# Start-up of the first projection: loading the first norm's gains, splitting the first weight slab, and the order of the opening transposes

A Trainium2 kernel in raw Bass, reviewed for correctness before it was run.

## The reference

~~~python
import math
import jax, jax.numpy as jnp
from jax import lax
import numpy as np
D_MODEL = 1024
BATCH = 1
SEQ = 512
DEPTH = 2
N_A = DEPTH // 2
N_B = DEPTH - N_A
CONV_WIDTH = 3
N_HEADS = 8
HEAD_DIM = 64
V_DIM = 2 * HEAD_DIM
D_FF = 4 * D_MODEL
Q_BLOCK = 128
EPS = 1e-6
NEG_INF = -1e30
kernel_name = "yoco_shortconv_diffattn_trunk"
def rms_norm(x, g):
    xf = x.astype(jnp.float32)
    y = xf * lax.rsqrt(jnp.mean(xf * xf, axis=-1, keepdims=True) + EPS)
    return (y * g.astype(jnp.float32)).astype(x.dtype)
def lambda_init_fn(layer_idx):
    return 0.8 - 0.6 * math.exp(-0.3 * layer_idx)
def short_conv_mixer(h, w_in, conv_w, w_out):
    bcv = h @ w_in
    b_gate, c_gate, v = jnp.split(bcv, 3, axis=-1)
    u = c_gate * v
    u = lax.conv_general_dilated(
        u, conv_w[:, None, :].astype(u.dtype),
        window_strides=(1,), padding=[(CONV_WIDTH - 1, 0)],
        dimension_numbers=("NWC", "WIO", "NWC"),
        feature_group_count=D_MODEL)
    return (b_gate * u) @ w_out
def squared_relu_mlp(h, w_up, w_down):
    a = jax.nn.relu(h @ w_up)
    return (a * a) @ w_down
def shared_kv(x, kv_norm, w_kv, k_norm):
    b, s, _ = x.shape
    kv = rms_norm(x, kv_norm) @ w_kv
    k = kv[..., :N_HEADS * 2 * HEAD_DIM].reshape(b, s, N_HEADS, 2, HEAD_DIM)
    k = rms_norm(k, k_norm)
    v = kv[..., N_HEADS * 2 * HEAD_DIM:].reshape(b, s, N_HEADS, V_DIM)
    return k, v
def diff_attention(h, k, v, w_q, q_norm, lq1, lk1, lq2, lk2, sub_norm, w_o, lam_init):
    b, s, _ = h.shape
    q = (h @ w_q).reshape(b, s, N_HEADS, 2, HEAD_DIM)
    q = rms_norm(q, q_norm)
    lam = (jnp.exp(jnp.sum(lq1.astype(jnp.float32) * lk1.astype(jnp.float32)))
           - jnp.exp(jnp.sum(lq2.astype(jnp.float32) * lk2.astype(jnp.float32)))
           + lam_init)
    scale = HEAD_DIM ** -0.5
    outs = []
    for i in range(s // Q_BLOCK):
        q_end = (i + 1) * Q_BLOCK
        qb = q[:, i * Q_BLOCK:q_end]
        kb = k[:, :q_end]
        vb = v[:, :q_end]
        sc = jnp.einsum('bqhcd,bkhcd->bhcqk', qb, kb,
                        preferred_element_type=jnp.float32) * scale
        q_pos = i * Q_BLOCK + jnp.arange(Q_BLOCK)
        k_pos = jnp.arange(q_end)
        causal = k_pos[None, :] <= q_pos[:, None]
        p = jax.nn.softmax(jnp.where(causal, sc, NEG_INF), axis=-1)
        a = p[:, :, 0] - lam * p[:, :, 1]
        outs.append(jnp.einsum('bhqk,bkhe->bqhe', a.astype(vb.dtype), vb))
    o = jnp.concatenate(outs, axis=1)
    o = rms_norm(o, sub_norm) * (1.0 - lam_init)
    return o.reshape(b, s, N_HEADS * V_DIM) @ w_o
def setup_inputs(seed: int = 0) -> dict:
    key = jax.random.key(seed)
    ks = jax.random.split(key, 24)
    f32 = jnp.float32
    def nrm(k, shape, scale):
        return jax.random.normal(k, shape, f32) * scale
    def gain(k, shape):
        return 1.0 + 0.02 * jax.random.normal(k, shape, f32)
    D = D_MODEL
    return {
        "x": jax.random.normal(ks[0], (BATCH, SEQ, D), f32),
        "a_norm": gain(ks[1], (N_A, D)),
        "a_w_in": nrm(ks[2], (N_A, D, 3 * D), D ** -0.5),
        "a_conv": nrm(ks[3], (N_A, CONV_WIDTH, D), CONV_WIDTH ** -0.5),
        "a_w_out": nrm(ks[4], (N_A, D, D), D ** -0.5),
        "kv_norm": gain(ks[5], (D,)),
        "w_kv": nrm(ks[6], (D, N_HEADS * 2 * HEAD_DIM + N_HEADS * V_DIM), D ** -0.5),
        "k_norm": gain(ks[7], (HEAD_DIM,)),
        "b_norm": gain(ks[8], (N_B, D)),
        "w_q": nrm(ks[9], (N_B, D, N_HEADS * 2 * HEAD_DIM), D ** -0.5),
        "q_norm": gain(ks[10], (N_B, HEAD_DIM)),
        "lam_q1": nrm(ks[11], (N_B, HEAD_DIM), 0.1),
        "lam_k1": nrm(ks[12], (N_B, HEAD_DIM), 0.1),
        "lam_q2": nrm(ks[13], (N_B, HEAD_DIM), 0.1),
        "lam_k2": nrm(ks[14], (N_B, HEAD_DIM), 0.1),
        "sub_norm": gain(ks[15], (N_B, V_DIM)),
        "w_o": nrm(ks[16], (N_B, N_HEADS * V_DIM, D), (N_HEADS * V_DIM) ** -0.5),
        "mlp_norm": gain(ks[17], (DEPTH, D)),
        "w_up": nrm(ks[18], (DEPTH, D, D_FF), D ** -0.5),
        "w_down": nrm(ks[19], (DEPTH, D_FF, D), D_FF ** -0.5),
    }
def reference(x, a_norm, a_w_in, a_conv, a_w_out, kv_norm, w_kv, k_norm,
              b_norm, w_q, q_norm, lam_q1, lam_k1, lam_q2, lam_k2, sub_norm,
              w_o, mlp_norm, w_up, w_down):
    k_sh = None
    v_sh = None
    for l in range(DEPTH):
        if l < N_A:
            x = x + short_conv_mixer(rms_norm(x, a_norm[l]), a_w_in[l],
                                     a_conv[l], a_w_out[l])
        else:
            j = l - N_A
            x = x + diff_attention(rms_norm(x, b_norm[j]), k_sh, v_sh, w_q[j],
                                   q_norm[j], lam_q1[j], lam_k1[j], lam_q2[j],
                                   lam_k2[j], sub_norm[j], w_o[j],
                                   lambda_init_fn(l))
        x = x + squared_relu_mlp(rms_norm(x, mlp_norm[l]), w_up[l], w_down[l])
        if l == N_A - 1:
            k_sh, v_sh = shared_kv(x, kv_norm, w_kv, k_norm)
    return x
_drawn_inputs = setup_inputs
def setup_inputs(seed=0):
    import zlib
    import numpy as np
    out = dict(_drawn_inputs(seed))
    spreads = {}
    factors = {'kv_norm': 6.849,
     'k_norm': 8.0,
     'b_norm': 8.0,
     'q_norm': 8.0,
     'lam_k1': 3.357,
     'lam_q2': 3.85,
     'lam_k2': 5.641,
     'sub_norm': 8.0,
     'mlp_norm': 2.83}
    for name, (base, spread) in spreads.items():
        noise = np.random.default_rng([zlib.crc32(name.encode()), seed]).standard_normal(out[name].shape)
        drawn = base * np.exp(spread * noise) if base else spread * noise
        out[name] = __import__('jax').numpy.asarray(drawn.astype(out[name].dtype))
    for name, factor in factors.items():
        out[name] = (out[name] * factor).astype(out[name].dtype)
    return out
~~~

## The kernel before

This version passed the check below.

Parts that the change does not touch are left out, as marked.

~~~python
import math
from contextlib import ExitStack
import concourse.bass as bass
from concourse import mybir
F32 = mybir.dt.float32
F32R = mybir.dt.float32r
BF16 = mybir.dt.bfloat16
ALU = mybir.AluOpType
ACT = mybir.ActivationFunctionType
AX_X = mybir.AxisListType.X
P = 128
T = 512
TB = T // P
D = 1024
KC = D // P
NQ = 4
H = 8
HD = 64
EPS = 1e-6
NEG = -1e30
LAM_INIT = 0.8 - 0.6 * math.exp(-0.3 * 1)
SLAB = 1024
N_PAR = 12
RAW = 2
RING = 4
AHEAD = 2
ACC = 4
BC, STAT = 6, 7
B_AT, B_O, B_T, B_Q = 4, 5, 6, 7
KV_BANKS = 6
Q_BANK = (4, 5, 0, 1, B_Q, B_Q, B_Q, B_Q)
QT_BANK = (B_T, B_O, B_T, B_O, B_T, B_T, B_T, B_T)
STEPS = 4 * H
WO_FILL = {(3, 1): (0,), (3, 2): (1,), (4, 1): (2,), (5, 1): (3,), (6, 1): (4,), (7, 1): (5,)}
WO_EARLY = {(2, 3): 0, (3, 3): 1, (4, 2): 2, (5, 2): 3}
K_T_AFTER = 7
X_BANK = (4, 5, 6, 7, 2, 3, 4, 5)
WO_BANK = (B_Q, 1, 2, 3, 0, 1, 2, 3)
WO_SPLITS = ((4, 5), (), (6,), (7,), (), (), (8,), (), (9,))
N_IN, N_OUT = 24, 8
PRODUCTS = 7
PER_Q = 8 + 2 * PRODUCTS
S_IN = 0
S_OUT = S_IN + N_IN
S_MLP0 = S_OUT + N_OUT
S_KV = S_MLP0 + NQ * PER_Q
S_Q = S_KV + 16
S_WO = S_Q + H
S_MLP1 = S_WO + 8
BASE = (S_MLP0, S_MLP1)
U_IN, U_OUT, U_KV, U_WO = 0, 24, 32, 48
U_UP = (32, 56)
# ... lines 53 to 68 left out
RA, RB, RC = (4, 5), (6, 7), (2, 3)
CHAIN = (RA, RC, RB, RA, RB, RA, RA)
FRESH = (True, True, True, False, False, False, False)
C_PART = ((0, 0), (0, 0), (1, 1), (0, 1), (0, 1), (1, 1), (1, 0))
ADDED = (0, 5, 1, 2, 3, 4, 6)
def added(q, p, tb):
    return 14 * q + 2 * ADDED[p] + tb + 1
KK = (2, 3, 0, 1)
KCH = (4, 5, 6, 7, 0, 1, 2, 3)
T_BANK = (6, 7, 6, 7, 4, 5, 6, 7)
def build(nc, x, a_norm, a_w_in, a_conv, a_w_out, kv_norm, w_kv, k_norm, b_norm, w_q, q_norm,
          lam_q1, lam_k1, lam_q2, lam_k2, sub_norm, w_o, mlp_norm, w_up, w_down, out):
    with ExitStack() as ctx:
        def sb(name, shape, dt=F32):
            return ctx.enter_context(nc.sbuf_tensor(name, shape, dt))
        def sem(name):
            return ctx.enter_context(nc.semaphore(name))
# ... lines 86 to 88 left out
        with nc.sbuf_tensor("ah", [P, 16, T], F32R) as ah:
# ... lines 90 to 92 left out
        a_raw = sb("a_raw", [P, KC, T])
        w_raw = sb("w_raw", [P, RAW, SLAB])
        w_hi = sb("w_hi", [P, RING, SLAB], F32R)
        w_lo = sb("w_lo", [P, RING, SLAB], F32R)
        rB = sb("rB", [P, T])
        work = sb("work", [P, 4096])
        sqsum = work[:, 3584:4096]
        ident = sb("ident", [P, P])
        identb = sb("identb", [P, P], BF16)
        maskb = sb("maskb", [P, P], BF16)
        ones2 = sb("ones2", [P, 2])
        mhalf = sb("mhalf", [P, 32])
        gains = sb("gains", [P, 5, KC])
        conv = sb("conv", [P, 3, KC])
        hg = sb("hg", [P, 3])
        hgs = sb("hgs", [P, 3])
        lamv = sb("lamv", [P, 4, HD])
        lamp = sb("lamp", [P, HD])
        lams = sb("lams", [P, 8])
        nms = sb("nms", [P, 4, TB])
        rcol = sb("rcol", [P, 4, TB])
        r2 = sb("r2", [P, TB])
        xsum = sb("xsum", [P, TB])
        qsum = sb("qsum", [P, 2, 8])
        qms = sb("qms", [P, 8, 8])
        qpw = sb("qpw", [P, 8, 8])
        k_ms = sb("k_ms", [P, 2, 32])
        k_rs = sb("k_rs", [P, 2, 32])
        osum = sb("osum", [P, TB])
        oeps = sb("oeps", [P, TB])
        oms = sb("oms", [P, TB])
        ors = sb("ors", [P, TB])
        nmax = sb("nmax", [P, 2, 2])
        rsum = sb("rsum", [P, 2, TB, 2])
        rinv = sb("rinv", [P, 2, 2])
        ps = ctx.enter_context(nc.psum_tensor("ps", [P, 8, T], F32))
        g_a, g_m0, g_m1, g_kv, g_b = range(5)
        mix = [work[:, i * T:(i + 1) * T] for i in range(7)]
        U0 = 2 * T
        sqb = [work[:, 6 * T - 1024 + i * T:6 * T - 1024 + (i + 1) * T] for i in range(2)]
        p_buf = [kv[:, 2 * i:2 * i + 2, :] for i in range(2)]
        a_buf = [kv[:, 4 + i, :] for i in range(2)]
        a_T = [work[:, (6 + i) * T:(7 + i) * T] for i in range(2)]
        q_raw = [kv[:, c, :] for c in (6, 7, 4, 5, 6, 7, 6, 7)]
        q_sq = [work[:, i * T:(i + 1) * T] for i in range(2)]
        q_nrm = [work[:, (4 + i) * T:(5 + i) * T] for i in range(2)]
        t_raw = kv[:, 8:16, :].rearrange("p (s a) c -> p s (a c)", a=2)
        q11, q21, q12, q22 = [b_raw[:, 2 * i:2 * i + 2, :] for i in range(4)]
        t1, t2 = t_raw[:, 0:2, :], t_raw[:, 2:4, :]
        b_src = [q11, q21, t1, t2, q22, q12, q11]
        a_11, a_12, a_21, a_22 = [a_raw[:, 4 * k:4 * k + 4, t * 256:(t + 1) * 256] for t, k in ((0, 0), (0, 1), (1, 0), (1, 1))]
        s_1, s_2, s_3 = [work[:, (2 + 2 * i) * T:(4 + 2 * i) * T].rearrange("p (k t) -> p k t", t=256) for i in range(3)]
        a_src = [a_11, a_12, s_1, s_2, s_1, s_3, a_22]
        a_op = [[[h[:, half, 2 * b:2 * b + 2, :].rearrange("p a (k t) -> p (a k) t", t=256) for half in range(2)] for b in range(4)]
                for h in (h1, h2)]
        v_all = kv[:, 8:16, :].rearrange("p a b -> p (a b)").rearrange("p (t f) -> p t f", t=TB)
        x_tok = kv[:, 0:8, :].rearrange("p a b -> p (a b)").rearrange("p (t f) -> p t f", t=TB)
        k_tok = [[kv[:, 4 * g:4 * g + 4, t * P:(t + 1) * P] for t in range(TB)] for g in range(2)]
        k_sq = [work[:, i * T:(i + 1) * T] for i in range(2)]
        r_up = mix[0:2]
        o_sb, o_sq = work[:, 2 * T:3 * T], work[:, 3 * T:4 * T]
        h_of = [h2, h1, h2, h2, h1, h2, h1]
        s_x = [sem(f"s_x{c2}") for c2 in range(KC // 2)]
        s_w0 = sem("s_w0")
        s_w0hi = sem("s_w0hi")
        s_w0lo = sem("s_w0lo")
        s_gain_a = sem("s_gain_a")
        s_conv = sem("s_conv")
        s_par = sem("s_par")
        s_raw = [sem(f"s_raw{i}") for i in range(RAW)]
        s_whi = sem("s_whi")
        s_wlo = sem("s_wlo")
        s_used = sem("s_used")
        s_acc = sem("s_acc")
        s_zero = sem("s_zero")
        s_cst = sem("s_cst")
        s_xt = sem("s_xt")
        s_xa = sem("s_xa")
        s_hi = sem("s_hi")
        s_lo = sem("s_lo")
        s_sq = sem("s_sq")
        s_add = sem("s_add")
        s_xsum = sem("s_xsum")
        s_nst = sem("s_nst")
        s_nms = sem("s_nms")
        s_nrc = sem("s_nrc")
        s_nbc = sem("s_nbc")
        s_rB = sem("s_rB")
        s_mix = sem("s_mix")
# ... lines 182 to 225 left out
        s_out = sem("s_out")
        win_d = a_w_in.rearrange("l (k p) c -> p (l k) c", p=P)
        wout_d = a_w_out.rearrange("l (k p) c -> p (l k) c", p=P)
        wkv_d = w_kv.rearrange("(k p) c -> p k c", p=P)
# ... lines 230 to 237 left out
        def _(sp):
            def load(n, src):
                if n >= RAW:
                    sp.wait_ge(s_wlo, entry(NQ - 1, 7 + n - S_KV) if S_KV <= n < S_KV + RAW else n - RAW + 1)
                dst = w_raw[:, n % RAW, :].rearrange("p (k c) -> p k c", k=src.shape[1])
                sp.dma_start(dst, src).then_inc(s_raw[n % RAW], 16)
            def load_up(q, j):
                if j >= 2:
                    sp.wait_ge(s_wlo, entry(q, j - 1))
                elif q % NQ:
                    sp.wait_ge(s_wlo, entry(q - 1, 7 + j))
                else:
                    sp.wait_ge(s_wlo, entry(q, j) - 1)
                n, c0 = raw_up(q, j), q % NQ * D + j * P
                sp.dma_start(w_raw[:, n % RAW, :].rearrange("p (k c) -> p k c", k=KC),
                             up_d[q // NQ][:, :, c0:c0 + P]).then_inc(s_raw[n % RAW], 16)
            def load_down(q, part):
                if q % NQ:
                    sp.wait_ge(s_wlo, entry(q - 1, (22, 12, 20, 18)[part]))
                k0, n0 = q % NQ * KC + 4 * (part % 2), T * (part // 2)
                for i in range(2):
                    sp.dma_start(b_raw[:, 2 * part + i, :].rearrange("p (k c) -> p k c", k=2),
                                 dn_d[q // NQ][:, k0 + 2 * i:k0 + 2 * i + 2, n0:n0 + T]).then_inc(s_b[part], 16)
            def mlp(layer):
                for q in range(layer * NQ, layer * NQ + NQ):
                    load_up(q, 0)
                    load_up(q, 1)
                    if q % NQ:
                        for part in (1, 3, 2, 0):
                            load_down(q, part)
                    for j in range(2, 8):
                        load_up(q, j)
            def small(dst, src):
                sp.dma_start(dst, src).then_inc(s_par, 16)
            def cols(w, c):
                return w[:, :, c * P:(c + 1) * P]
            def load_x(c2):
                two = slice(c2 * 2 * P, (c2 + 1) * 2 * P)
                sp.dma_start(x_tok[:, :, two], x_d[:, :, two]).then_inc(s_x[c2], 16)
            load_x(0)
            sp.dma_start(w_raw[:, 0, 0:4 * P].rearrange("p (k c) -> p k c", k=4),
                         win_d[:, 0:4, KC * P:(KC + 1) * P]).then_inc(s_w0, 16)
            load_x(1)
            sp.dma_start(w_raw[:, 0, 4 * P:8 * P].rearrange("p (k c) -> p k c", k=4),
                         win_d[:, 4:8, KC * P:(KC + 1) * P]).then_inc(s_raw[0], 16)
            load_x(2)
            load_x(3)
            for j in range(KC):
                for i, part in enumerate((1, 2, 0)):
                    if j or i:
                        load(S_IN + 3 * j + i, cols(win_d, part * KC + j))
                    if j == 0 and i == 2:
                        with nc.allow_non_contiguous_dma(reason="conv taps: one float a feature"):
                            sp.dma_start(conv[:, :, :], a_conv.rearrange("l w (k p) -> p (l w) k", p=P)).then_inc(s_conv, 16)
                if j == 2:
                    with nc.allow_non_contiguous_dma(reason="gains: one float a feature"):
                        small(gains[:, g_m0:g_m1 + 1, :], mlp_norm.rearrange("l (k p) -> p l k", p=P))
                        small(gains[:, g_kv, :], kv_norm.rearrange("(k p) -> p k", p=P))
                        small(gains[:, g_b, :], b_norm.rearrange("l (k p) -> p (l k)", p=P))
                if j == 4:
                    with nc.allow_non_contiguous_dma(reason="gains: one float a feature"):
                        for c in range(2):
                            small(hg[c * HD:(c + 1) * HD, 0:1], q_norm.rearrange("l d -> d l"))
# ... lines 301 to 317 left out
            for m in range(KC):
                if m == 6:
                    sp.wait_ge(s_S, STEPS)
                    for part in (0, 2, 3, 1):
                        load_down(NQ, part)
                load(S_WO + m, cols(wo_d, m))
            mlp(1)
            for p in (4, 5, 1, 6):
                half, nh = C_PART[p]
                for tb in range(2):
                    t = 2 * half + tb
                    sp.wait_ge(s_dv, added(2 * NQ - 1, p, tb))
                    sp.dma_start(out_d[:, t, nh * T:(nh + 1) * T], x_tok[:, t, nh * T:(nh + 1) * T]).then_inc(s_out, 16)
            sp.wait_ge(s_out, 16 * KC)
        @block.gpsimd
        def _(pool):
            nc.gpsimd.memset(ident[:], 0.0).then_inc(s_zero, 1)
            nc.gpsimd.memset(maskb[:], 0.0).then_inc(s_zero, 1)
            pool.wait_ge(s_zero, 2)
            nc.gpsimd.affine_select(out=ident[:], in_=ident[:], compare_op=ALU.not_equal, fill=1.0, base=0,
                                    pattern=[[-1, P]], channel_multiplier=1).then_inc(s_zero, 1)
            nc.gpsimd.affine_select(out=maskb[:], in_=maskb[:], compare_op=ALU.is_ge, fill=NEG, base=0,
# ... lines 340 to 377 left out
            norm(NORM_M1)
        @block.tensor
        def _(pe):
            def wait_slab(n):
# ... lines 382 to 385 left out
            def product(bank, n, src, ks, wait_chunk=None):
                s = slot(n)
                for k in ks:
                    if wait_chunk is not None:
                        wait_chunk(k)
                    for i, (w, half) in enumerate(((w_hi, 0), (w_hi, 1), (w_lo, 0))):
                        last = nc.tensor.matmul(ps[:, bank, :], w[:, s, k * P:(k + 1) * P], src(half, k),
                                                start=(k == 0 and i == 0), stop=(k == KC - 1 and i == 2))
                return last
# ... lines 395 to 402 left out
            def norm_sums(i):
                pe.wait_ge(s_add, 8 * i)
                for t in range(TB):
                    last = nc.tensor.matmul(ps[:, STAT, 2 * t:2 * t + 2], sqsum[:, t * P:(t + 1) * P], ones2[:],
                                            start=True, stop=True)
                last.then_inc(s_nst, 1)
            def spread(bank, col, done):
                for t in range(TB):
                    last = nc.tensor.matmul(ps[:, bank, t * P:(t + 1) * P], col(t), ident[:], start=True, stop=True)
                last.then_inc(done, 1)
            def norm_spread(i):
                pe.wait_ge(s_nrc, i + 1)
                spread(BC, lambda t: rcol[:, i, t:t + 1].to_broadcast([P, P]), s_nbc)
            def transpose_x(c):
                pe.wait_ge(s_x[c // 2], 16)
                if c >= 6:
                    pe.wait_ge(s_xa, c - 5)
                    pe.wait_ge(s_lo, c - 5)
                for t in range(TB):
                    last = nc.tensor.transpose(ps[:, X_BANK[c], t * P:(t + 1) * P], x_tok[:, t, c * P:(c + 1) * P], ident[:])
                last.then_inc(s_xt, 1)
            def first_slab(k):
                if k == 0:
                    pe.wait_ge(s_w0lo, 1)
                if k == 4:
                    wait_slab(S_IN)
                return product(0, S_IN, operand(I_A), (k,), chunks_of(I_A))
            pe.wait_ge(s_zero, 5)
            pe.wait_ge(s_cst, 2)
            for _ in range(8):
                nc.tensor.matmul(ps[:, 0, 0:P], ident[:], ident[:], start=True, stop=True)
            for c in range(4):
                transpose_x(c)
            first_slab(0)
            for c in range(4, 6):
                transpose_x(c)
            for k in range(1, 3):
                first_slab(k)
            for c in range(6, KC):
                transpose_x(c)
            for k in range(3, KC):
                last = first_slab(k)
            last.then_inc(s_used, 1)
            for n in range(1, N_IN):
                if n in (2, 3):
                    pe.wait_ge(s_xa, n + 1)
                if n == 3:
                    pe.wait_ge(s_xa, 5)
                    norm_spread(NORM_A)
                dense(S_IN + n, U_IN + n, I_A)
            for m in range(KC):
                dense(S_OUT + m, U_OUT + m, I_Z, m == 0)
            def tokens_T(m):
                if m >= 2:
                    pe.wait_ge(s_fc, m - 1)
                for t in range(TB):
                    last = nc.tensor.transpose(ps[:, RA[m % 2], t * P:(t + 1) * P], xT[:, m, t * P:(t + 1) * P], ident[:])
                last.then_inc(s_fT, 1)
            def delta_T(i):
                c = KCH[i]
                if i == 0:
                    pe.wait_ge(s_dv, added(NQ - 1, 5, 1))
# ... lines 465 to 468 left out
                for t in range(TB):
                    last = nc.tensor.transpose(ps[:, T_BANK[i], t * P:(t + 1) * P], x_tok[:, t, c * P:(c + 1) * P], ident[:])
                last.then_inc(s_dT, 1)
            def up_unit(q, j):
# ... lines 473 to 482 left out
                for k in range(KC):
                    if v == first:
                        pe.wait_ge(s_lo, 8 * inp + k + 1)
                    for i, (w, half) in enumerate(((w_hi, 0), (w_hi, 1), (w_lo, 0))):
                        last = nc.tensor.matmul(ps[:, v % 4, :], w[:, s_, k * P:(k + 1) * P], h_of[inp][:, half, k, :],
                                                start=(k == 0 and i == 0), stop=(k == KC - 1 and i == 2))
                last.then_inc(s_used, 1)
            def down_product(q, p, amid=None):
# ... lines 491 to 493 left out
                for tb in range(2):
# ... lines 495 to 508 left out
                    for k in range(4):
                        s_ = slot(entry(q, 8 + 2 * p + k // 2))
                        cols = slice((k % 2) * T, (k % 2 + 1) * T)
                        for i, (half, w) in enumerate(((0, w_hi), (0, w_lo), (1, w_hi))):
                            last = nc.tensor.matmul(ps[:, CHAIN[p][tb], :], op[half][:, k, tb * P:(tb + 1) * P], w[:, s_, cols],
                                                    start=(FRESH[p] and k == 0 and i == 0), stop=(k == 3 and i == 2),
                                                    skip_group_check=not FRESH[p])
# ... lines 516 to 597 left out
            def queries_T(u):
# ... lines 599 to 607 left out
                for hh in range(4):
                    last = nc.tensor.transpose(ps[:, QT_BANK[u], hh * P:(hh + 1) * P],
                                               q_nrm[u % 2][:, hh * P:(hh + 1) * P], ident[:])
                last.then_inc(s_qT, 1)
            def scores(m):
# ... lines 613 to 621 left out
                for j, (qh, kh) in enumerate(((0, 0), (0, 1), (1, 0))):
                    for c in range(2):
                        rows = slice(c * HD, (c + 1) * HD)
                        nc.tensor.matmul(ps[:, 2 * b + c, 0:kw], h2[rows, qh, h, i * P:(i + 1) * P],
                                         ah[rows, 8 * kh + h, 0:kw], start=(j == 0), stop=False)
                for c in range(2):
                    last = nc.tensor.matmul(ps[:, 2 * b + c, i * P:(i + 1) * P], identb[:], maskb[:], start=False, stop=True)
                last.then_inc(s_S, 1)
            def weights_T(n):
# ... lines 631 to 633 left out
                for j in range(n % 4 + 1):
                    last = nc.tensor.transpose(ps[:, B_AT, j * P:(j + 1) * P], a_buf[n % 2][:, j * P:(j + 1) * P], ident[:])
                last.then_inc(s_T, 1)
            def values(n):
# ... lines 638 to 641 left out
                for j in range(i + 1):
                    last = nc.tensor.matmul(ps[:, B_O, i * P:(i + 1) * P], a_T[n % 2][:, j * P:(j + 1) * P],
                                            v_all[:, j, h * P:(h + 1) * P], start=(j == 0), stop=(j == i))
                last.then_inc(s_pv, 1)
            def out_T(h):
# ... lines 647 to 651 left out
                for i in range(TB):
                    last = nc.tensor.transpose(ps[:, B_T, i * P:(i + 1) * P], o_sb[:, i * P:(i + 1) * P], ident[:])
                last.then_inc(s_oT, 1)
            def project_out(m, ks):
# ... lines 656 to 687 left out
                    out_T(h - 1)
                weights_T(n)
            pe.wait_ge(s_exp, 2 * STEPS)
            project_out(1, range(5, 6))
            project_out(2, range(0, 2))
            values(STEPS - 1)
            project_out(2, range(2, 6))
            project_out(3, range(0, 6))
            for m in range(ACC):
                project_out(m, range(6, 7))
            out_T(H - 1)
            for m in range(ACC):
                project_out(m, range(7, 8)).then_inc(s_used, 1)
            for m in range(ACC, KC):
                if m > ACC:
                    wait_acc(U_WO + m)
                wait_slab(S_WO + m)
                product(WO_BANK[m], S_WO + m, operand(I_O), range(KC)).then_inc(s_used, 1)
            mlp(1)
        @block.scalar
        def _(act):
            with nc.allow_non_contiguous_dma(reason="gains: one float a feature"):
                act.dma_start(gains[:, g_a, :], a_norm.rearrange("l (k p) -> p (l k)", p=P)).then_inc(s_gain_a, 16)
            def split(n):
                act.wait_ge(s_raw[n % RAW], 16 * (raw(n) // RAW + 1))
                if n >= RING:
                    act.wait_ge(s_used, used(n - RING))
                nc.scalar.activation(w_hi[:, slot(n), :], w_raw[:, n % RAW, :], ACT.Copy).then_inc(s_whi, 1)
            def chunk_hi(i, m, g):
                nc.scalar.activation(h_of[i][:, 0, m, :], xT[:, m, :], ACT.Copy, scale=gains[:, g, m:m + 1]).then_inc(s_hi, 1)
            def square(i, m, c):
                if 8 * (i - 1) + m >= 2:
                    act.wait_ge(s_add, 8 * (i - 1) + m - 1)
                nc.scalar.activation(sqb[m % 2], xT[:, c, :], ACT.Square).then_inc(s_sq, 1)
            def row_scales(count):
                act.wait_ge(s_nbc, count)
                nc.scalar.activation(rB[:], ps[:, BC, :], ACT.Copy).then_inc(s_rB, 1)
            def x_hi(c):
                act.wait_ge(s_xt, c + 1)
                nc.scalar.activation(h2[:, 0, c, :], ps[:, X_BANK[c], :], ACT.Copy, scale=gains[:, g_a, c:c + 1]).then_inc(s_hi, 1)
            def x_copy(c):
                act.wait_ge(s_lo, c + 1)
                nc.scalar.activation(xT[:, c, :], ps[:, X_BANK[c], :], ACT.Copy).then_inc(s_xa, 1)
            act.wait_ge(s_cst, 1)
            nc.scalar.activation(rsum[:, 0, 0, :], ones2[:], ACT.Copy)
            act.wait_ge(s_gain_a, 16)
            x_hi(0)
            act.wait_ge(s_w0, 16)
            nc.scalar.activation(w_hi[:, 0, 0:4 * P], w_raw[:, 0, 0:4 * P], ACT.Copy).then_inc(s_w0hi, 1)
            x_hi(1)
            act.wait_ge(s_raw[0], 16)
            nc.scalar.activation(w_hi[:, 0, 4 * P:8 * P], w_raw[:, 0, 4 * P:8 * P], ACT.Copy).then_inc(s_whi, 1)
            x_hi(2)
            x_hi(3)
            x_copy(0)
            x_copy(1)
            for c in range(4, KC):
                x_hi(c)
            split(1)
            split(2)
            def row_sum(t):
                nc.scalar.activation(a_raw[:, 2 * t:2 * t + 2, :].rearrange("p a b -> p (a b)"), x_tok[:, t, :], ACT.Square,
                                     accum_out=xsum[:, t:t + 1]).then_inc(s_xsum, 1)
            for c in (4, 5, 2, 3):
                x_copy(c)
            for c2 in range(KC // 2):
                act.wait_ge(s_x[c2], 16)
            for t in range(3):
                row_sum(t)
            split(3)
# ... lines 758 to 760 left out
            for n in range(N_IN):
# ... lines 762 to 765 left out
                if n % 3 == 2:
                    j = n // 3
                    act.wait_ge(s_mix, 9 * (j + 1))
                    nc.scalar.activation(h1[:, 0, j, :], mix[5 + j % 2], ACT.Copy).then_inc(s_hi, 1)
            for m in range(KC):
                split(S_OUT + m + AHEAD)
# ... lines 772 to 776 left out
            def hi(q, e):
                if e < 8:
                    n = raw_up(q, e)
                    act.wait_ge(s_raw[n % RAW], 16 * (n // RAW + 1))
                    src = w_raw[:, n % RAW, :]
                else:
                    p, i = divmod(e - 8, 2)
# ... lines 784 to 788 left out
                act.wait_ge(s_used, used(entry(q, e) - RING))
                nc.scalar.activation(w_hi[:, slot(entry(q, e)), :], src, ACT.Copy).then_inc(s_whi, 1)
            def copy_x(m):
                act.wait_ge(s_fT, m + 1)
                nc.scalar.activation(x_tok[:, :, m * P:(m + 1) * P], ps[:, RA[m % 2], :].rearrange("p (t c) -> p t c", t=TB),
                                     ACT.Copy).then_inc(s_fc, 1)
            def squared(q, j):
                act.wait_ge(s_up, 8 * q + j + 1)
# ... lines 797 to 799 left out
            def a_hi(q, p, ks=slice(0, 4)):
# ... lines 801 to 805 left out
                else:
                    act.wait_ge(s_asq, 8 * q + (4 if p == 0 else 8 if p == 6 else 4 + ks.stop))
                nc.scalar.activation(a_op[q // NQ][(PRODUCTS * q + p) % 4][0][:, ks, :], a_src[p][:, ks, :], ACT.Copy).then_inc(s_xhi, 1)
            def mlp(layer, at_end):
                for q in range(layer * NQ, layer * NQ + NQ):
# ... lines 811 to 869 left out
            for n in range(16):
# ... lines 871 to 885 left out
                if n > K_T_AFTER:
# ... lines 887 to 889 left out
                    act.wait_ge(s_kT, h + 1)
                    nc.scalar.activation(ah[:, h, :], ps[:, BC + h % 2, :], ACT.Copy, scale=hgs[:, 1:2]).then_inc(s_khi, 1)
            def take_q(u):
                if u in (3, 7):
# ... lines 894 to 896 left out
                if u >= 4:
                    act.wait_ge(s_qn, (1, 2, 5, 6)[u - 4])
                nc.scalar.activation(q_raw[u], ps[:, Q_BANK[u], :], ACT.Copy).then_inc(s_qsq, 1)
                if u >= 2:
                    act.wait_ge(s_qst, u - 1)
# ... lines 902 to 920 left out
            def evacuate(n):
# ... lines 922 to 924 left out
                kw = (n % 4 + 1) * P
                nc.scalar.activation(a_T[n % 2][:, 0:kw], ps[:, B_AT, 0:kw], ACT.Copy).then_inc(s_ev, 1)
            def copy_o(h):
                act.wait_ge(s_pv, 4 * h + 4)
                if h:
                    act.wait_ge(s_oT, h)
                    act.wait_ge(s_oms, h)
                nc.scalar.activation(o_sb, ps[:, B_O, :], ACT.Copy).then_inc(s_oc, 1)
                nc.scalar.activation(o_sq, ps[:, B_O, :], ACT.Square).then_inc(s_oc, 1)
            def out_hi(h):
                act.wait_ge(s_oT, h + 1)
                nc.scalar.activation(h2[:, 0, h, :], ps[:, B_T, :], ACT.Copy, scale=hgs[:, 2:3]).then_inc(s_hi, 1)
            for n in range(16, 20):
                split(S_KV + n + AHEAD)
# ... lines 939 to 976 left out
        def _(dve):
            V = nc.vector
# ... lines 979 to 983 left out
            def split(n):
                dve.wait_ge(s_whi, n + 1)
                V.tensor_tensor(w_lo[:, slot(n), :], w_raw[:, n % RAW, :], w_hi[:, slot(n), :].bitcast(F32),
                                ALU.subtract).then_inc(s_wlo, 1)
            def chunk_lo(i, pos, m, g):
                dve.wait_ge(s_hi, 8 * i + pos + 1)
                V.scalar_tensor_tensor(h_of[i][:, 1, m, :], xT[:, m, :], gains[:, g, m:m + 1],
                                       h_of[i][:, 0, m, :].bitcast(F32), ALU.mult, ALU.subtract).then_inc(s_lo, 1)
            def residual(n, bank, m):
                dve.wait_ge(s_used, n + 1)
                V.tensor_tensor(xT[:, m, :], ps[:, bank, :], xT[:, m, :], ALU.add).then_inc(s_acc, 1)
            def mean_squares(i):
                dve.wait_ge(s_nst, i)
                V.tensor_scalar(nms[:, i, :], ps[:, STAT, 0:2 * TB].rearrange("p (t c) -> p t c", c=2)[:, :, 0], 1.0 / D, EPS,
                                ALU.mult, ALU.add).then_inc(s_nms, 1)
            V.memset(ones2[:], 1.0).then_inc(s_cst, 1)
            V.memset(mix[2][:, 0:2], 0.0).then_inc(s_mix, 1)
            mixed[0] += 1
            dve.wait_ge(s_zero, 3)
            V.tensor_copy(identb[:], ident[:]).then_inc(s_cst, 1)
            def x_lo(c):
                dve.wait_ge(s_hi, c + 1)
                V.scalar_tensor_tensor(h2[:, 1, c, :], ps[:, X_BANK[c], :], gains[:, g_a, c:c + 1],
                                       h2[:, 0, c, :].bitcast(F32), ALU.mult, ALU.subtract).then_inc(s_lo, 1)
            dve.wait_ge(s_gain_a, 16)
            x_lo(0)
            dve.wait_ge(s_w0hi, 1)
            V.tensor_tensor(w_lo[:, 0, 0:4 * P], w_raw[:, 0, 0:4 * P], w_hi[:, 0, 0:4 * P].bitcast(F32),
                            ALU.subtract).then_inc(s_w0lo, 1)
            x_lo(1)
            dve.wait_ge(s_whi, 1)
            V.tensor_tensor(w_lo[:, 0, 4 * P:8 * P], w_raw[:, 0, 4 * P:8 * P], w_hi[:, 0, 4 * P:8 * P].bitcast(F32),
                            ALU.subtract).then_inc(s_wlo, 1)
            for c in range(2, KC):
                x_lo(c)
            split(1)
            split(2)
            split(3)
            cr, u, t0, br = mix[0], work[:, U0:U0 + T + 2], mix[1], mix[4]
            for n in range(N_IN):
                if n == 0:
                    dve.wait_ge(s_xsum, TB)
                    V.tensor_scalar(nms[:, NORM_A, :], xsum[:], 1.0 / D, EPS, ALU.mult, ALU.add).then_inc(s_nms, 1)
                    split(2 + AHEAD)
                    dve.wait_ge(s_rB, 1)
                    dve.wait_ge(s_conv, 16)
                elif n > 2:
                    split(n + AHEAD)
                j = n // 3
# ... lines 1033 to 1044 left out
                else:
# ... lines 1046 to 1053 left out
                    dve.wait_ge(s_hi, 8 * I_Z + j + 1)
                    V.tensor_tensor(h1[:, 1, j, :], z, h1[:, 0, j, :].bitcast(F32), ALU.subtract).then_inc(s_lo, 1)
            for m in range(KC):
                split(S_OUT + m + AHEAD)
# ... lines 1058 to 1062 left out
            def lo(q, e):
                src = w_raw[:, raw_up(q, e) % RAW, :] if e < 8 else b_src[(e - 8) // 2][:, e % 2, :]
                slot_ = slot(entry(q, e))
                dve.wait_ge(s_whi, entry(q, e + 1))
                V.tensor_tensor(w_lo[:, slot_, :], src, w_hi[:, slot_, :].bitcast(F32), ALU.subtract).then_inc(s_wlo, 1)
            def rectified(q, j):
                v = 8 * q + j
# ... lines 1070 to 1073 left out
            def t_sum(q, i, half):
# ... lines 1075 to 1085 left out
                out_, x_, y_ = ((t1, q12, q11), (t2, q22, t1), (q12, q22, q12), (q11, q21, t2))[i]
                V.tensor_tensor(out_[:, half, :], x_[:, half, :], y_[:, half, :], ALU.subtract).then_inc(s_tsum, 1)
            def s_sum(q, which):
                if which == 3:
                    dve.wait_ge(s_asq, 8 * q + 4)
                    V.tensor_tensor(s_3, a_11, a_21, ALU.subtract).then_inc(s_ssum, 1)
                elif which in ("1a", "1b"):
                    ks = slice(0, 2) if which == "1a" else slice(2, 4)
                    dve.wait_ge(s_asq, 8 * q + 4 + ks.stop)
                    V.tensor_tensor(s_1[:, ks, :], a_21[:, ks, :], a_22[:, ks, :], ALU.add).then_inc(s_ssum, 1)
                elif which == 2:
                    dve.wait_ge(s_ssum, 5 * q + 3)
                    V.tensor_tensor(s_2, s_1, a_11, ALU.subtract).then_inc(s_ssum, 1)
                else:
                    dve.wait_ge(s_ssum, 5 * q + 4)
                    dve.wait_ge(s_xlo, PRODUCTS * q + 3)
                    V.tensor_tensor(s_1, a_12, s_2, ALU.subtract).then_inc(s_ssum, 1)
            a_split = [0]
            def a_lo(q, p, ks=slice(0, 4)):
                op = a_op[q // NQ][(PRODUCTS * q + p) % 4]
                a_split[0] += 1
                dve.wait_ge(s_xhi, a_split[0])
                ins = V.tensor_tensor(op[1][:, ks, :], a_src[p][:, ks, :], op[0][:, ks, :].bitcast(F32), ALU.subtract)
                if ks.stop == 4:
                    ins.then_inc(s_xlo, 1)
# ... lines 1111 to 1215 left out
            def lambda_and_gains():
# ... lines 1217 to 1222 left out
                dve.wait_ge(s_lam, 1)
                V.tensor_tensor(lams[:, 4:5], lams[:, 3:4], lams[:, 2:3], ALU.subtract).then_inc(s_cst, 1)
                dve.wait_ge(s_cst, 8)
                V.tensor_scalar(lams[:, 5:6], lams[:, 4:5], -LAM_INIT, None, ALU.add).then_inc(s_cst, 1)
            for n in range(16):
# ... lines 1228 to 1261 left out
                if n > K_T_AFTER:
                    h = n - K_T_AFTER - 1
                    dve.wait_ge(s_khi, h + 1)
                    V.scalar_tensor_tensor(ah[:, 8 + h, :], ps[:, BC + h % 2, :], hgs[:, 1:2], ah[:, h, :].bitcast(F32),
                                           ALU.mult, ALU.subtract).then_inc(s_kg, 1)
            V.scalar_tensor_tensor(r2[:], rcol[:, NORM_B, :], 1.0 / HD, rcol[:, NORM_B, :], ALU.mult, ALU.mult).then_inc(s_cst, 1)
            dve.wait_ge(s_cst, 10)
# ... lines 1269 to 1284 left out
            def q_lo(u):
                g, t = divmod(u, 4)
                dve.wait_ge(s_qhi, u + 1)
                V.scalar_tensor_tensor(h2[:, 1, 4 * g:4 * g + 4, t * P:(t + 1) * P],
                                       ps[:, QT_BANK[u], :].rearrange("p (h q) -> p h q", h=4), hgs[:, 0:1],
                                       h2[:, 0, 4 * g:4 * g + 4, t * P:(t + 1) * P].bitcast(F32),
                                       ALU.mult, ALU.subtract).then_inc(s_qlo, 1)
            def row_max(m):
                b = m % 2
# ... lines 1294 to 1325 left out
            def out_lo(h):
                dve.wait_ge(s_hi, 8 * I_O + h + 1)
                V.scalar_tensor_tensor(h2[:, 1, h, :], ps[:, B_T, :], hgs[:, 2:3], h2[:, 0, h, :].bitcast(F32),
                                       ALU.mult, ALU.subtract).then_inc(s_lo, 1)
            for n in range(16, 20):
                split(S_KV + n + AHEAD)
# ... lines 1332 to 1382 left out
_INS = ["x", "a_norm", "a_w_in", "a_conv", "a_w_out", "kv_norm", "w_kv", "k_norm", "b_norm", "w_q", "q_norm",
        "lam_q1", "lam_k1", "lam_q2", "lam_k2", "sub_norm", "w_o", "mlp_norm", "w_up", "w_down"]
def kernel(**inputs):
# ... lines 1386 to 1390 left out
    for name in _INS:
        a = np.ascontiguousarray(inputs[name])
        arrays[f"in_{name}"] = a
        args.append(nc.dram_tensor(f"in_{name}", a.shape, mybir.dt.from_np(a.dtype), kind="ExternalInput").ap())
    out = nc.dram_tensor("out_x", (1, T, D), F32, kind="ExternalOutput").ap()
# ... lines 1396 to 1399 left out
~~~

## The change

The change shortens the time before the first real matmul. The gains of the first norm now arrive as eight contiguous rows of 128 floats. The tensor engine turns them into columns with a small transpose placed among its warm-up matmuls, and the vector engine copies them into `gains`. The first weight slab's chunk 0 gets its own DMA and its own hi/lo split, so the first product can start after two input transposes instead of four. The remaining transposes are interleaved with the next chunks.

~~~diff
--- before.py
+++ after.py
@@ -111,8 +111,9 @@
         lams = sb("lams", [P, 8])
         nms = sb("nms", [P, 4, TB])
         rcol = sb("rcol", [P, 4, TB])
         r2 = sb("r2", [P, TB])
+        g_rows = sb("g_rows", [KC, P])
         xsum = sb("xsum", [P, TB])
         qsum = sb("qsum", [P, 2, 8])
         qms = sb("qms", [P, 8, 8])
         qpw = sb("qpw", [P, 8, 8])
@@ -156,8 +157,11 @@
         s_w0 = sem("s_w0")
         s_w0hi = sem("s_w0hi")
         s_w0lo = sem("s_w0lo")
         s_gain_a = sem("s_gain_a")
+        s_gT = sem("s_gT")
+        s_gain = sem("s_gain")
+        s_w0a = sem("s_w0a")
         s_conv = sem("s_conv")
         s_par = sem("s_par")
         s_raw = [sem(f"s_raw{i}") for i in range(RAW)]
         s_whi = sem("s_whi")
@@ -273,11 +277,12 @@
                 return w[:, :, c * P:(c + 1) * P]
             def load_x(c2):
                 two = slice(c2 * 2 * P, (c2 + 1) * 2 * P)
                 sp.dma_start(x_tok[:, :, two], x_d[:, :, two]).then_inc(s_x[c2], 16)
+            sp.dma_start(w_raw[:, 0, 0:P], win_d[:, 0, KC * P:(KC + 1) * P]).then_inc(s_w0a, 16)
             load_x(0)
-            sp.dma_start(w_raw[:, 0, 0:4 * P].rearrange("p (k c) -> p k c", k=4),
-                         win_d[:, 0:4, KC * P:(KC + 1) * P]).then_inc(s_w0, 16)
+            sp.dma_start(w_raw[:, 0, P:4 * P].rearrange("p (k c) -> p k c", k=3),
+                         win_d[:, 1:4, KC * P:(KC + 1) * P]).then_inc(s_w0, 16)
             load_x(1)
             sp.dma_start(w_raw[:, 0, 4 * P:8 * P].rearrange("p (k c) -> p k c", k=4),
                          win_d[:, 4:8, KC * P:(KC + 1) * P]).then_inc(s_raw[0], 16)
             load_x(2)
@@ -421,27 +426,34 @@
                 for t in range(TB):
                     last = nc.tensor.transpose(ps[:, X_BANK[c], t * P:(t + 1) * P], x_tok[:, t, c * P:(c + 1) * P], ident[:])
                 last.then_inc(s_xt, 1)
             def first_slab(k):
-                if k == 0:
-                    pe.wait_ge(s_w0lo, 1)
+                if k < 2:
+                    pe.wait_ge(s_w0lo, k + 1)
                 if k == 4:
                     wait_slab(S_IN)
                 return product(0, S_IN, operand(I_A), (k,), chunks_of(I_A))
             pe.wait_ge(s_zero, 5)
             pe.wait_ge(s_cst, 2)
-            for _ in range(8):
+            for i in range(8):
                 nc.tensor.matmul(ps[:, 0, 0:P], ident[:], ident[:], start=True, stop=True)
-            for c in range(4):
-                transpose_x(c)
+                if i == 5:
+                    pe.wait_ge(s_gain_a, 16)
+                    nc.tensor.transpose(ps[:, STAT, 0:KC], g_rows[:], ident[0:KC, 0:KC]).then_inc(s_gT, 1)
+            transpose_x(0)
+            transpose_x(1)
             first_slab(0)
-            for c in range(4, 6):
-                transpose_x(c)
-            for k in range(1, 3):
+            transpose_x(2)
+            pe.wait_ge(s_gain, 1)
+            transpose_x(3)
+            first_slab(1)
+            transpose_x(4)
+            transpose_x(5)
+            for k in range(2, 4):
                 first_slab(k)
             for c in range(6, KC):
                 transpose_x(c)
-            for k in range(3, KC):
+            for k in range(4, KC):
                 last = first_slab(k)
             last.then_inc(s_used, 1)
             for n in range(1, N_IN):
                 if n in (2, 3):
@@ -705,10 +717,9 @@
                 product(WO_BANK[m], S_WO + m, operand(I_O), range(KC)).then_inc(s_used, 1)
             mlp(1)
         @block.scalar
         def _(act):
-            with nc.allow_non_contiguous_dma(reason="gains: one float a feature"):
-                act.dma_start(gains[:, g_a, :], a_norm.rearrange("l (k p) -> p (l k)", p=P)).then_inc(s_gain_a, 16)
+            act.dma_start(g_rows[:], a_norm.rearrange("l (k p) -> (l k) p", p=P)).then_inc(s_gain_a, 16)
             def split(n):
                 act.wait_ge(s_raw[n % RAW], 16 * (raw(n) // RAW + 1))
                 if n >= RING:
                     act.wait_ge(s_used, used(n - RING))
@@ -729,12 +740,14 @@
                 act.wait_ge(s_lo, c + 1)
                 nc.scalar.activation(xT[:, c, :], ps[:, X_BANK[c], :], ACT.Copy).then_inc(s_xa, 1)
             act.wait_ge(s_cst, 1)
             nc.scalar.activation(rsum[:, 0, 0, :], ones2[:], ACT.Copy)
-            act.wait_ge(s_gain_a, 16)
+            act.wait_ge(s_w0a, 16)
+            nc.scalar.activation(w_hi[:, 0, 0:P], w_raw[:, 0, 0:P], ACT.Copy).then_inc(s_w0hi, 1)
+            act.wait_ge(s_gain, 1)
             x_hi(0)
             act.wait_ge(s_w0, 16)
-            nc.scalar.activation(w_hi[:, 0, 0:4 * P], w_raw[:, 0, 0:4 * P], ACT.Copy).then_inc(s_w0hi, 1)
+            nc.scalar.activation(w_hi[:, 0, P:4 * P], w_raw[:, 0, P:4 * P], ACT.Copy).then_inc(s_w0hi, 1)
             x_hi(1)
             act.wait_ge(s_raw[0], 16)
             nc.scalar.activation(w_hi[:, 0, 4 * P:8 * P], w_raw[:, 0, 4 * P:8 * P], ACT.Copy).then_inc(s_whi, 1)
             x_hi(2)
@@ -1004,12 +1017,16 @@
             def x_lo(c):
                 dve.wait_ge(s_hi, c + 1)
                 V.scalar_tensor_tensor(h2[:, 1, c, :], ps[:, X_BANK[c], :], gains[:, g_a, c:c + 1],
                                        h2[:, 0, c, :].bitcast(F32), ALU.mult, ALU.subtract).then_inc(s_lo, 1)
-            dve.wait_ge(s_gain_a, 16)
+            dve.wait_ge(s_w0hi, 1)
+            V.tensor_tensor(w_lo[:, 0, 0:P], w_raw[:, 0, 0:P], w_hi[:, 0, 0:P].bitcast(F32), ALU.subtract).then_inc(s_w0lo, 1)
+            dve.wait_ge(s_gT, 1)
+            V.tensor_copy(gains[:, g_a, :], ps[:, STAT, 0:KC]).then_inc(s_gain, 1)
+            dve.wait_ge(s_gain, 1)
             x_lo(0)
-            dve.wait_ge(s_w0hi, 1)
-            V.tensor_tensor(w_lo[:, 0, 0:4 * P], w_raw[:, 0, 0:4 * P], w_hi[:, 0, 0:4 * P].bitcast(F32),
+            dve.wait_ge(s_w0hi, 2)
+            V.tensor_tensor(w_lo[:, 0, P:4 * P], w_raw[:, 0, P:4 * P], w_hi[:, 0, P:4 * P].bitcast(F32),
                             ALU.subtract).then_inc(s_w0lo, 1)
             x_lo(1)
             dve.wait_ge(s_whi, 1)
             V.tensor_tensor(w_lo[:, 0, 4 * P:8 * P], w_raw[:, 0, 4 * P:8 * P], w_hi[:, 0, 4 * P:8 * P].bitcast(F32),
~~~

## The check

The check is the build for the chip, then a run in the instruction-level simulator with its race detector on. The run must end, and the outputs must be finite and agree with the reference within bounds. The ways it can end:

A. it passes
B. a data race: two accesses to the same memory (SBUF, PSUM or DRAM) that nothing orders, a PSUM bank conflict among them
C. a semaphore race: a wait that different increments can meet, or an increment or clear that is not ordered with a wait and can change what the wait sees
D. deadlock or hang: instructions wait on each other for ever, whether the build finds the cycle, the simulator stops, or the run times out
E. NaN or inf turns up in an output or on the way
F. wrong values: finite, but they differ from the reference by more than the check allows
G. a read of memory that was never written or still holds another tile's data, or an access out of bounds
H. the build refuses the kernel: no space, an operand or instruction that the hardware rules do not allow, or a check of the builder such as low-precision accumulation
I. the chip stops the program with an error

## The review, before the run

**Gain path.** `act.dma_start(g_rows[:], ...)` raises `s_gain_a` to 16, and only PE waits on it, before the small transpose. `g_rows` is [8,128] and `ident[0:KC, 0:KC]` is 8×8, so the output is [128,8] in fp32. That matches `ps[:, STAT, 0:KC]`, and element (p,k) is gain k·128+p, the layout of the old DMA. Only 8 partitions are read, all written. `ident` is complete, since PE has waited for `s_zero` 5.

DVE waits for `s_gT`, copies into `gains[:, g_a, :]`, raises `s_gain`, and waits on it itself before `x_lo(0)`. This closes its same-engine read-after-write. ACT waits for `s_gain` before `x_hi(0)`. The visible readers of the `g_a` row are `x_hi` and `x_lo`.

**Bank 7.** STAT is 7 and `X_BANK[3]` is also 7, so this bank is shared. PE executes `pe.wait_ge(s_gain, 1)` before `transpose_x(3)`, so the DVE read has ended before the bank is overwritten. While DVE reads bank 7, PE can touch only bank 0 (warm-ups, `first_slab(0)`) and banks 4, 5, 6 (`transpose_x(0..2)`). No bank conflict.

**Bank 0.** Warm-ups 6 and 7 still come before `first_slab(0)`. From the first start flag to the last stop flag, only `first_slab` writes bank 0. The interleaved transposes go to banks 6, 7, 2, 3, 4, 5.

**Reused banks 4 and 5.** `transpose_x(6)` and `transpose_x(7)` keep their waits on `s_xa` and `s_lo` (1, then 2). ACT issues `x_copy(0)` and `x_copy(1)` before `x_hi(4)`, so these counts arrive.

**Slab 0 counts.** `s_w0a` and `s_w0` each reach 16 once. `s_w0hi` is raised twice by ACT: columns 0:P, then P:4P. DVE waits for 1, then 2. `s_w0lo` is raised twice by DVE, and PE waits for `k + 1` at k = 0 and 1. Chunks 2 and 3 lie in the second piece, covered by the wait at k = 1. Chunk 4 keeps `wait_slab(S_IN)`. The three DMAs cover 0:P, P:4P and 4P:8P with `win_d` chunks 0, 1:4 and 4:8, with no gap or overlap. The reload of raw slot 0 waits for `s_wlo` 1, which follows all three DVE reads in order. Those follow the ACT reads through `s_w0hi` and `s_whi`.

**Deadlock.**
- PE needs `s_gain_a` (DMA), `s_zero` and `s_cst`, none of which depends on the new waits.
- ACT splits chunk 0 after `s_w0a`, then waits for `s_gain`, which needs DVE past `s_w0hi` 1 and `s_gT`. Both come earlier.
- `first_slab(0)` needs `x_hi(0)` and `x_lo(0)`, which need only transpose 0.
- `first_slab(1)` needs `s_w0hi` 2, which ACT raises after `x_hi(0)`.
- `x_hi(3)` needs four transposes, and transpose 3 precedes `first_slab(1)`.
- `first_slab(3)` needs `x_lo(3)`, which needs nothing from transposes 6 or 7. No cycle.

**Numerics.** The transposed gains are the same fp32 values. The accumulation order over k is unchanged.

**Space.** This deserves the least trust. `g_rows` costs 512 bytes on every partition. If the hidden tensors are `xT`, `h1`, `h2`, `kv` and a `b_raw` over the space of `ah`, the large buffers take 218 KiB and the visible small ones about 4.1 KiB. The new total is about 227,900 of the 229,376 bytes the Trainium skill's "SBUF — State Buffer" page gives as active. About 1.4 KiB is left, less alignment. The same page's 16 KiB descriptor scratch cannot be reserved in full here, or the earlier version would not have fitted. A failure would need an odd-sized reserve or coarse padding.

The DMA shapes agree on both sides, and the rows are contiguous, so the dropped non-contiguous permission is not needed. Three more semaphores, on a visible few dozen, stay below the 256 on the core, of which some are reserved.

A 90%, B 2%, C 1%, D 1%, E 0.5%, F 1%, G 0.5%, H 3.5%, I 0.5%.

Forecast: A.

## The result

The version passed the check. It also gave the right result on a Trainium2 chip.

## Which parts matter

Each of these was run through the same check:

- the change without its part at lines 709 to 710 (from `with nc.allow_non_contiguous_dma(reason="gains: one float a feature"):`) of the kernel before: produced NaN or inf ("NonfiniteError: ps has 1024 nan elements, 100%")
- the change without its part at lines 733 to 1011 (from `act.wait_ge(s_gain_a, 16)`) of the kernel before: read memory that it had not written, or went out of bounds ("RuntimeError: Attempt to read data for sbuf tensor gains (id: 23) accessed memory that's uninitialized")

## Why

**Gains: one writer, two readers.** The old DMA wrote `gains[:, g_a, :]` directly. Now `act.dma_start(g_rows[:], ...)` fills [8,128], PE waits `pe.wait_ge(s_gain_a, 16)` and transposes, and DVE waits for `s_gT` and copies. ACT's `x_hi(0)` waits for `s_gain`, not for `s_gain_a`.

Both part-left-out runs bear on this chain.
- With the old gain DMA kept, nothing in the printed code writes `g_rows`, yet `s_gain_a` still reaches 16 and lets PE through. The tool reported "ps has 1024 nan elements, 100%". 1024 is 128×8, the size of `ps[:, STAT, 0:KC]`.
- With the ACT and DVE part left out, nothing copies PSUM into the `g_a` row, and `s_gain_a` now announces only `g_rows`. The tool reported an uninitialized read of `gains`. By code order the first such reader is `x_hi(0)`, since `x_lo(0)` waits for `s_hi`.

So the semaphore kept its name and count while its meaning moved. In the printed code both old waiters, ACT and DVE, moved to `s_gain`, and PE took over the wait on `s_gain_a`.

**DVE reading its own copy.** `x_lo(0)` takes `gains[:, g_a, c:c+1]` as a per-partition scalar that DVE wrote just before. The Trainium skill's page "VectorE: DVE Perf Modes" reports that a [P,1] result of a reduction, used as the next operation's scalar with no semaphore between the two, was read stale. Here `dve.wait_ge(s_gain, 1)` separates them. The order is also implied: `x_lo(0)` waits for `s_hi` 1, which ACT raises only after its own `s_gain` wait.

**Bank 7.** STAT and `X_BANK[3]` are the same bank. `pe.wait_ge(s_gain, 1)` stands before `transpose_x(3)`, so the DVE copy ends before the overwrite. Between the small transpose, which itself writes bank 7, and that wait, PE writes only banks 0, 4, 5 and 6. Running four transposes first, as before, without that wait would let PE write bank 7 while DVE reads it (not run). In the new order `first_slab(0)` may already imply the wait through `s_lo`, but `chunks_of` is among the lines left out, so this is not settled.

**Split counts.** ACT raises `s_w0hi` after columns 0:P and again after P:4P. DVE waits for 1, then 2, and raises `s_w0lo` to 1, then 2. PE waits `k + 1` for k = 0 and 1, and chunks 2 and 3 lie in the second piece. The DMAs cover 0:P, P:4P and 4P:8P once each.

One possible slip here would deadlock. In code order ACT splits piece one, waits for `s_gain`, runs `x_hi(0)`, then raises `s_w0hi` to 2. DVE waits for `s_w0hi` 1, splits, then copies the gains. Had DVE asked for 2 before the copy, it would wait for ACT while ACT waited for `s_gain` (not run).

**The open sum in bank 0.** `first_slab` starts its group at k = 0 and stays open across the transposes. The skill's PSUM page says a starting write clears bits only in its own bank and quadrants. The transposes use banks 2 to 7, so the partial sum survives. Putting one into bank 0 would have spoiled it (not run).

**Not settled.** No run removes a single wait, so the runs do not show which waits are strictly needed. No timing is shown.

## On a chip

Because the version also gave the right result on a Trainium2 chip, the layout and arithmetic are not left to the simulator alone. One correct chip run does not exercise every arrival order of the three slab DMAs and the gain DMA; for those the argument rests on the semaphore waits in the code. Whether the start-up is faster is not shown.

## The review in hindsight

The forecast was right. The deciding steps were following the new gain chain from DMA to PE to DVE to ACT, noticing that "STAT is 7 and `X_BANK[3]` is also 7", and writing out the ACT, DVE and PE orders so that the `s_gain` and `s_w0hi` waits formed no cycle. Its remark that only PE waits on `s_gain_a` matters most in light of the runs: in the run without the ACT and DVE part, those engines are back to waiting on that semaphore, the copy into `gains` is gone as well, and `gains` is read unwritten.

It was right that the DVE's own `s_gain` wait closes the read-after-write; it could have added that `x_lo(0)` is also ordered through `s_hi`. It gave least trust to SBUF space, working from openly assumed sizes of tensors in lines left out. The build accepted the kernel, and the more instructive risk was the changed meaning of `s_gain_a`.

## What to carry to other kernels

When a direct load becomes a load plus an on-chip transform, the old semaphore, if it stays on the load, still fires but now announces the staging buffer. List every waiter of it and move each consumer to a semaphore raised by the last writer. Here, leaving out the ACT and DVE part, the copy included, gave an uninitialized read, and leaving the new load out sent NaN into PSUM. When the staging result borrows a PSUM bank, find the next writer of that bank and the wait that precedes it.
